# Two attention MoE layers, the first dilated, then a state-space and pooling layer

A Trainium2 kernel in raw Bass, and a series of changes to it. Each change is traced through the code, then its result is given.

Each engine has a `Lane` that records its instructions in program order, counts its completions on one semaphore, and inserts waits on marks given as `after`; the lanes are played inside one block at the end. Weight units stream through a ring of six slots; all but the `w_ada` units are split into a high and a low part by ScalarE and VectorE and feed TensorE, whose sums in eight PSUM banks are read out by ScalarE and VectorE. `Rotation` hands out tiles and banks together with the marks of their last users. In attention, the stages of one pair and group are interleaved with the projections of the next, and the list `deferred` holds the merge over three dilation groups. Most large intermediates are views of one SBUF arena, so the marks alone keep their uses apart.

## The inputs

The reference program's inputs, by name, type and shape:

~~~text
x: float32 [1, 512, 1024]
c: float32 [1, 1024]
w_ada: float32 [2, 1024, 6144]
b_ada: float32 [2, 6144]
norm_mix: float32 [2, 1024]
norm_ffn: float32 [2, 1024]
rel_bias: float32 [32, 48]
a_w_in: float32 [1, 1024, 9216]
a_w_out: float32 [1, 1024, 1024]
a_q_norm: float32 [1, 64]
a_k_norm: float32 [1, 64]
b_w_in: float32 [1, 1024, 3088]
b_f_bias: float32 [1, 16]
b_w_out: float32 [1, 1024, 1024]
b_q_norm: float32 [1, 64]
b_k_norm: float32 [1, 64]
router_group_w: float32 [2, 1024, 4]
router_group_b: float32 [2, 4]
router_expert_w: float32 [2, 1024, 16]
router_expert_b: float32 [2, 16]
w_gate: float32 [2, 16, 1024, 256]
w_up: float32 [2, 16, 1024, 256]
w_down: float32 [2, 16, 256, 1024]
norm_g_2: float32 [1, 1024]
w_in_2: float32 [1, 1024, 4096]
b_in_2: float32 [1, 4096]
ssm_log_dt_2: float32 [1, 32]
ssm_lam_re_2: float32 [1, 32, 64]
ssm_lam_im_2: float32 [1, 32, 64]
ssm_b_re_2: float32 [1, 32, 64, 16]
ssm_b_im_2: float32 [1, 32, 64, 16]
ssm_c_re_2: float32 [1, 32, 16, 64]
ssm_c_im_2: float32 [1, 32, 16, 64]
ssm_d_2: float32 [1, 512]
ssm_w_glu_2: float32 [1, 512, 512]
ssm_b_glu_2: float32 [1, 512]
pool_w_2: float32 [1, 4, 128, 128]
pool_scale_2: float32 [1, 512]
w_branch_a_2: float32 [1, 512, 1024]
w_branch_b_2: float32 [1, 512, 1024]
w_out_2: float32 [1, 1024, 1024]
final_norm_g_2: float32 [1024]
~~~

## The kernel

This version passes the check below. Parts that the changes do not touch are left out, as marked.

~~~python
from contextlib import ExitStack
import numpy as np
import concourse.bass as bass
from concourse import mybir
F32 = mybir.dt.float32
F32R = mybir.dt.float32r
ALU = mybir.AluOpType
ACT = mybir.ActivationFunctionType
AX = mybir.AxisListType.X
P = 128
SEQ = 512
D = 1024
KT = D // P
TB = SEQ // P
HD = 64
HEADS = D // HD
PAIRS = HEADS // 2
GROUPS = 3
DILATION = (1, 4, 16)
N_EXP = 16
EPG = 4
FF = D // 4
EPS = 1e-6
NEG = -1.0e30
UNIT = KT * P
SLOTS = 6
SPLITS = 3
ARENA = 23616
DIAG = (384, 256, 64)
DIAG_AT = (0, 384, 640)
SSM_W = 512
SG = 32
SC = 16
SP_ = 64
ST = SG * SP_ // P
CH = 8
NCH = SEQ // CH
ADA_AFTER = ((1, 1, 0), (2, 1, 1), (2, 1, 1))
POOL_WINDOWS = (2, 4, 8, 16)
COLS = {}
def _columns():
    at = 0
    for name, width in (("norm_mix", 16), ("norm_ffn", 16), ("c", 8), ("b_ada", 96), ("gains", 4),
                        ("f_bias", 1), ("norm_g", 8), ("b_in", 32), ("lam_re", ST), ("lam_im", ST),
                        ("log_dt", ST), ("ssm_d", 4), ("b_glu", 4), ("pool_scale", 4),
                        ("final_g", 8)):
        COLS[name] = (at, at + width)
        at += width
    return at
N_COLS = _columns()
# ... lines 51 to 61 left out
        def expert(e):
            return [(f"w_{x}{layer}", 2 * e + n) for n in range(2) for x in ("gate", "up")]
# ... lines 64 to 78 left out
class Lane:
    def __init__(self, sem):
        self.sem, self.count, self.steps, self.reached = sem, 0, [], {}
    def wait(self, marks):
        for mark in marks:
# ... lines 84 to 86 left out
            if self.reached.get(sem.name, 0) < value:
                self.reached[sem.name] = value
                self.steps.append((None, (sem, value), {}, None))
    def do(self, instruction, *args, after=(), signal=True, **kw):
        self.wait(after)
        if not signal:
            self.steps.append((instruction, args, kw, None))
            return None
        self.count += 1
        self.steps.append((instruction, args, kw, (self.sem, 1)))
        return (self.sem, self.count)
    def last(self):
        return (self.sem, self.count) if self.count else None
    def play(self, engine):
        for instruction, args, kw, inc in self.steps:
            if instruction is None:
                engine.wait_ge(args[0], args[1])
            elif inc is None:
                instruction(*args, **kw)
            else:
                instruction(*args, **kw).then_inc(*inc)
class Rotation:
    def __init__(self, tiles):
        self.tiles, self.users, self.n = tiles, [[] for _ in tiles], -1
    def take(self):
        self.n += 1
        i = self.n % len(self.tiles)
        users, self.users[i] = self.users[i], []
        return i, self.tiles[i], users
    def used(self, i, *marks):
        self.users[i] += marks
def build(nc, a, out):
    ctx = ExitStack()
    with ctx:
        def sb(name, shape, dt=F32):
            return ctx.enter_context(nc.sbuf_tensor(name, shape, dt))
        def sem(name):
            return ctx.enter_context(nc.semaphore(name))
        bank = [ctx.enter_context(nc.psum_tensor(f"bank{i}", [P, 512], F32)) for i in range(8)]
        pe, act, dve, pool = (Lane(sem(f"{n}_done")) for n in ("pe", "act", "dve", "pool"))
        sp = Lane(sem("sp_unused"))
        V, S, T, G = nc.vector, nc.scalar, nc.tensor, nc.gpsimd
        dma_count = {}
        def dma(lane, engine, dst, src, s, after=()):
            lane.wait(after)
            dma_count[s.name] = dma_count.get(s.name, 0) + 16
            lane.steps.append((engine.dma_start, (dst, src), {}, (s, 16)))
            return (s, dma_count[s.name])
        def everything():
            return [lane.last() for lane in (pe, act, dve, pool)]
        def phase():
            marks = everything()
            for lane in (pe, act, dve, pool):
                lane.wait(marks)
# ... lines 141 to 174 left out
        def cut(at, shape):
            n = int(np.prod(shape))
            assert at + n <= ARENA, (at, n)
            names = "abcd"[:len(shape)]
            v = arena[:, at:at + n]
            if len(shape) > 1:
                v = v.rearrange(f"p ({' '.join(names)}) -> p {' '.join(names)}",
                                **{k: s for k, s in zip(names, shape)})
            return v
        def col(name, i=0, n=1):
            return cols[:, COLS[name][0] + i:COLS[name][0] + i + n]
        s_cols, s_const, s_x, s_bias, s_scratch, s_out = (sem(n) for n in (
            "columns_loaded", "constants_loaded", "x_loaded", "bias_rows", "scratch_moved", "out_stored"))
        cols_in = dma(sp, nc.sync, cols[:, :], a["cols"], s_cols)
        for dst, src in ((ident, "ident"), (halves, "halves")):
            const_in = dma(pool, G, dst[:, :], a[src], s_const)
        x_in = dma(act, S, x[:, :, :], a["x"], s_x)
        slots = Rotation([ring[:, i, :] for i in range(SLOTS)])
        order = weight_order()
        loaded, splits = [], []
        high_free = [[] for _ in range(SPLITS)]
        def is_ada(n):
            return order[n][0].startswith("w_ada")
        def load_next():
            assert len(loaded) < SLOTS or len(loaded) - SLOTS in consumed
            name, unit = order[len(loaded)]
            i, tile, users = slots.take()
            loaded.append((i, tile, dma(sp, nc.sync, tile, a[name][unit], slot_sem[i], users)))
        def load_ahead():
            while len(loaded) - SLOTS in consumed and len(loaded) < len(order):
                load_next()
        consumed = set()
        split_n = [0, 0]
        def split_next():
            n = split_n[0]
            while n < len(order) and is_ada(n):
                splits.append(None)
                n += 1
            split_n[0] = n + 1
            if n >= len(order):
                return
            while len(loaded) <= n:
                load_next()
            i, tile, arrived = loaded[n]
            j = split_n[1] % SPLITS
            split_n[1] += 1
            high, low = w_high[:, j, :], w_low[:, j, :]
            m = act.do(S.activation, high, tile, ACT.Copy, after=[arrived, *high_free[j]])
            m = dve.do(V.tensor_tensor, low, tile, high.bitcast(F32), sub, after=[m, *high_free[j]])
            high_free[j] = []
            slots.used(i, m)
            consumed.add(n)
            splits.append((j, high, low, m))
        used_n = [0]
        def next_unit(name, unit):
            n = used_n[0]
            assert order[n] == (name, unit), (order[n], name, unit)
            used_n[0] += 1
            return n
        def matmuls(steps, after):
            pe.wait(after)
            for n, (o, w, m, start, stop) in enumerate(steps):
                mark = pe.do(T.matmul, o, w, m, start=start, stop=stop, signal=n == len(steps) - 1)
            return mark
# ... lines 239 to 243 left out
        class Unit:
            def __init__(self, name, unit, ahead=2):
# ... lines 246 to 252 left out
                self.low = low.rearrange("p (k n) -> p k n", n=P)
            def times(self, o, moving, after=(), cols=range(KT), first=True, last=True, final=True):
                pe.wait([self.ready, *after])
                steps = []
# ... lines 257 to 267 left out
        def linear(name, unit, moving, o, after):
            return Unit(name, unit).times(o, moving, after)
        def halve(value, high, low, after, dst_free=(), engine=None):
            m = act.do(S.activation, high, value, ACT.Copy, after=[*after, *dst_free])
            lane, e = engine or (dve, V)
            return lane.do(e.tensor_tensor, low, value, high.bitcast(F32), sub, after=[m, *dst_free])
        eps_set = dve.do(V.memset, eps[:, :], EPS)
        ones_set = dve.do(V.memset, ones[:, :], 1.0)
        e1 = act.do(S.activation, ada_in[:, :], col("c", 0, KT), ACT.Exp, scale=-1.0, after=[cols_in])
        e2 = dve.do(V.tensor_scalar, ada_in[:, :], ada_in[:, :], 1.0, None, add, after=[e1, cols_in])
        e3 = dve.do(V.reciprocal, ada_in[:, :], ada_in[:, :], after=[e2])
        ada_ready = dve.do(V.tensor_tensor, ada_in[:, :], ada_in[:, :], col("c", 0, KT), mul, after=[e3])
        for i in range(4):
            gain_ready = dve.do(V.tensor_scalar, gain[:, i:i + 1], col("gains", i),
                                HD ** -0.5 if i % 2 == 0 else 1.0, None, mul)
        ada_prod = Rotation([cut(22016, [UNIT])])
        first_prod = Rotation([cut(UNIT * i, [UNIT]) for i in range(3)])
        ada_sum = Rotation([sb(f"ada_sum{i}", [P, P]) for i in range(2)])
        def ada_unit(layer, unit, banks, products=ada_prod, multiplier=(pool, G)):
            n = next_unit(f"w_ada{layer}", unit)
            while len(loaded) <= n:
                load_next()
            while len(splits) <= n:
                splits.append(None)
                split_n[0] = len(splits)
            i, tile, arrived = loaded[n]
            pi, prod, pu = products.take()
            lane, e = multiplier
            m = lane.do(e.tensor_tensor, prod.rearrange("p (k n) -> p k n", n=P),
                        tile.rearrange("p (k n) -> p k n", n=P),
                        ada_in[:, :].unsqueeze(2).broadcast_to([P, KT, P]), mul,
                        after=[arrived, ada_ready, *pu])
            slots.used(i, m)
            consumed.add(n)
            si, part, su = ada_sum.take()
            m = dve.do(V.tensor_reduce, part[:, :], prod.rearrange("p (k n) -> p n k", n=P), AX, add,
                       after=[m, *su])
            products.used(pi, m)
            ada_pending.append((layer, unit, banks, si, part, m))
        ada_pending = []
        def ada_finish(keep=0):
            if len(ada_pending) <= keep:
                return None
            bi, b, users = ada_pending[0][2].take()
            todo, ada_pending[:] = ada_pending[:len(ada_pending) - keep], ada_pending[len(ada_pending) - keep:]
            for n, (layer, unit, banks, si, part, m) in enumerate(todo):
                done = matmuls([(b[:, n:n + 1], part[:, :], ones[:, 0:1], True, True)], [m, ones_set, *users])
                ada_sum.used(si, done)
            for n, (layer, unit, banks, si, part, m) in enumerate(todo):
                mark = dve.do(V.tensor_tensor, mod[:, layer, unit:unit + 1], b[:, n:n + 1],
                              col("b_ada", 48 * layer + unit), add, after=[done])
            todo[0][2].used(bi, mark)
            return mark
        def inverse_root(width, summed):
            logged = act.do(S.activation, rs[:, :], bank[2][:, :], ACT.Ln, bias=eps[:, :],
                            scale=1.0 / width, after=[summed, eps_set, *rs_free])
            norm_free[:] = [logged]
            return act.do(S.activation, rs[:, :], rs[:, :], ACT.Exp, scale=-0.5, after=[logged])
        def ln_and_exp():
            act.do(S.preload_act_table_set, "natural_log_exp_and_others", signal=False)
        class Norm:
            def __init__(self):
                self.waiting, self.n = None, 0
            def feed(self, k, mark):
                i, tile, users = sq.take()
                squared = act.do(S.activation, tile[:, :], x[:, k, :], ACT.Square, after=[mark, *users])
                self.sum_up()
                self.waiting = (i, tile, squared)
            def sum_up(self):
                if self.waiting:
                    i, tile, squared = self.waiting
                    self.summed = matmuls([(bank[2][:, :], ones[:, :], tile[:, :], self.n == 0,
                                            self.n == KT - 1)], [squared, ones_set, *norm_free])
                    sq.used(i, self.summed)
                    self.n += 1
                    self.waiting = None
            def scale(self):
                ln_and_exp()
                self.sum_up()
                assert self.n == KT
                return inverse_root(D, self.summed)
            def apply(self, weight, shift, after, h_free=()):
                while split_n[1] - sum(x is not None for x in splits[:used_n[0]]) < 2:
                    split_next()
                inverse = self.scale()
                found, scaled = [], []
                def scale_tile(k):
                    i, v, users = vals.take()
                    m = dve.do(V.scalar_tensor_tensor, v[:, :], x[:, k, :], weight(k), rs[:, :],
                               mul, mul, after=[inverse, *after, *users])
                    rs_free[:] = [m]
                    scaled.append((i, v, m))
                scale_tile(0)
                for k in range(KT):
                    if k + 1 < KT:
                        scale_tile(k + 1)
                    i, v, m = scaled[k]
                    if shift is None:
                        m = halve(v[:, :], h_high[:, k, :], h_low[:, k, :], [m], h_free)
                    else:
                        m = act.do(S.activation, h_high[:, k, :], v[:, :], ACT.Identity, bias=shift(k),
                                   after=[m, *h_free])
                        m = dve.do(V.scalar_tensor_tensor, h_low[:, k, :], v[:, :], shift(k),
                                   h_high[:, k, :].bitcast(F32), add, sub, after=[m, *h_free])
                    vals.used(i, m)
                    found.append((h_high[:, k, :], h_low[:, k, :], m))
                return found
        norm_free, rs_free = [], []
        def modulated(layer, half, norm, sums, after):
            sc = mod[:, layer, 24 * half + 8:24 * half + 16]
            m = dve.do(V.scalar_tensor_tensor, scale_in[:, :], sc, 1.0, col(norm, 8 * layer, 8),
                       add, mul, after=after)
            return sums.apply(lambda k: scale_in[:, k:k + 1],
                              lambda k: mod[:, layer, 24 * half + k:24 * half + k + 1], [m, *after])
        QK = [cut(at, [4, SEQ]) for at in (0, 2048)]
        prob = Rotation([cut(4096 + 512 * i, [SEQ]) for i in range(4)])
# ... lines 384 to 387 left out
        O = cut(14848, [2, GROUPS, SEQ])
# ... lines 389 to 407 left out
            def __init__(self, layer, g, f, side, banks, h_in):
                self.layer, self.g, self.f, self.side = layer, g, f, side
                self.banks, self.h_in, self.ready, self.pending = banks, h_in, [], []
                self.unit = self.bank = None
# ... lines 412 to 448 left out
        def attention(layer, g, f, side, proj):
# ... lines 450 to 535 left out
            def values(c, hh):
# ... lines 537 to 546 left out
                if c == len(chunks) - 1 and hh == 1:
# ... lines 548 to 552 left out
                    o_done[g] = mark
            def widen(src):
                vi, v, vu = vals.take()
                wide = dve.do(V.tensor_copy, v[:, :].rearrange("p (t h n) -> p t h n", t=TB, h=2),
                              src[:, g, 2 * f:2 * f + 2, :].rearrange("p h t -> p t h").unsqueeze(3)
                              .broadcast_to([P, TB, 2, HD]), after=[stats_done[0], *vu])
                return vi, v, wide
            def spread(widened, dst):
                vi, v, wide = widened
                i, b, users = tr_banks.take()
                done = matmuls([(b[:, P * t:P * t + P], v[:, P * t:P * t + P], ident[:, :], True, True)
                                for t in range(TB)], [wide, *users])
                vals.used(vi, done)
                if dst is None:
                    return i, b, done
                m = act.do(S.activation, grouped(dst, g), straight(b[:, :], g), ACT.Copy,
                           after=[done, *rows_free])
                tr_banks.used(i, m)
                return m
            widened = []
            def widen_all():
                if layer == 1:
                    d = stat_d[:, g, 2 * f:2 * f + 2, :]
                    stats_done[0] = dve.do(V.reciprocal, d, d, after=stats_done)
                widened.extend(widen(src) for src in ((stat_m, stat_d) if layer == 0 else (stat_d,)))
            def rows():
                if layer == 0:
                    row_marks.append(spread(widened[0], m_rows[:, g, :]))
                    row_marks.append(spread(widened[1], d_rows[:, g, :]))
                    return
                i, b, done = spread(widened[0], None)
                m = dve.do(V.tensor_tensor, mixed[:, f, :], mixed[:, f, :], b[:, :], mul,
                           after=[done, o_done[0]])
                tr_banks.used(i, m)
                mixed_done.append(m)
            def merge():
                if layer == 1 or g < GROUPS - 1:
                    return
                marks, row_marks[:] = list(row_marks), []
                top, part = merge_tmp[:, 0, :], merge_tmp[:, 1, :]
                def step(*args, after=()):
                    return dve.do(V.tensor_tensor, *args, after=[dve.last(), *after])
                step(top, m_rows[:, 0, :], m_rows[:, 1, :], ALU.max, after=[*marks, *rows_free])
                step(top, top, m_rows[:, 2, :], ALU.max)
                for j in range(GROUPS):
                    m = step(m_rows[:, j, :], m_rows[:, j, :], top, sub)
                def exponentials():
                    for j in range(GROUPS):
                        e = act.do(S.activation, m_rows[:, j, :], m_rows[:, j, :], ACT.Exp, after=[m])
                    deferred.append(lambda: combine(e))
                def combine(e):
                    for j in range(GROUPS):
                        dst = top if j == 0 else part
                        pool.do(G.tensor_tensor, dst, O[:, f % 2, j, :], m_rows[:, j, :], mul,
                                after=[pool.last(), e, m, o_marks[j]])
                        if j:
                            added = pool.do(G.tensor_tensor, top, top, part, add, after=[pool.last()])
                    for j in range(GROUPS):
                        step(d_rows[:, j, :], d_rows[:, j, :], m_rows[:, j, :], mul, after=[e])
                        if j:
                            step(d_rows[:, 0, :], d_rows[:, 0, :], d_rows[:, j, :], add)
                    dve.do(V.reciprocal, d_rows[:, 0, 0:256], d_rows[:, 0, 0:256], after=[dve.last()])
                    deferred.append(lambda: divide(added))
                def divide(added):
                    dve.do(V.reciprocal, d_rows[:, 0, 256:], d_rows[:, 0, 256:])
                    m = step(mixed[:, f, :], top, d_rows[:, 0, :], mul, after=[added])
                    rows_free[:] = [m]
                    o_free[f % 2] = [m]
                    mixed_done.append(m)
                o_marks = dict(o_done)
                deferred.append(exponentials)
            stages = [[] for _ in range(6)]
            n = len(chunks)
            gap = 1 if n == 3 else 2
            for at in range(6):
                for c, step in ((at - gap - 1, values), (at - gap, turn), (at - 1, powers), (at, logits)):
                    if 0 <= c < n:
                        for hh in range(2):
# ... lines 631 to 643 left out
        def attend(layer, todo, h_in, extra):
            ln_and_exp()
            stages = []
            for n, (g, f) in enumerate([*todo, (None, None)]):
                if g is None:
                    mixed_in = []
                    ada_finish()
                    def mixed_halves(pairs):
                        for k in pairs:
                            m = halve(mixed[:, k, :], h_high[:, k, :], h_low[:, k, :],
                                      [mixed_done[k], projected])
                            mixed_in.append((h_high[:, k, :], h_low[:, k, :], m))
                    started = []
                    def start_unit(n, part):
                        if part == 0:
                            started.append((Unit(f"w_out{layer}", n, 2 - n), *proj_banks.take()))
                        unit, bi, b, users = started[n]
                        cols_ = range(4) if part == 0 else range(4, KT - 1)
                        unit.times(b[:, :], lambda k: mixed_in[cols_[k]], users, cols_, part == 0,
                                   False, False)
                    projected = pe.last()
                    mixed_halves(range(PAIRS - 1))
                    for n, stage in enumerate(stages):
                        for step in stage:
                            step()
                        if n < 4:
                            start_unit(n // 2, n % 2)
                    while deferred:
                        deferred.pop(0)()
                    mixed_halves([PAIRS - 1])
                    mixed_done.clear()
                    return lambda k: mixed_in[k], started
                proj = Projector(layer, g, f, n % 2, proj_banks, h_in)
                for c in range(3):
                    proj.half(c, 0)
                    if stages:
                        for step in stages.pop(0):
                            step()
                    for finish in proj.pending:
                        finish()
                    proj.pending = []
                    proj.half(c, 1)
                    extra(n, c)
                    if deferred:
                        deferred.pop(0)()
                    if stages:
                        for step in stages.pop(0):
                            step()
                assert not stages
                for finish in proj.pending:
                    finish()
                stages = attention(layer, g, f, n % 2, proj)
        def project_out(name, x_gate, src, banks, started=()):
            sums = Norm()
            for n in range(KT):
                if n < len(started):
                    unit, i, b, users = started[n]
                    done = unit.times(b[:, :], lambda k: src(KT - 1), [], [KT - 1], first=False)
                else:
                    i, b, users = banks.take()
                    done = linear(name, n, src, b[:, :], users)
                if x_gate is None:
                    m = dve.do(V.tensor_tensor, x[:, n, :], x[:, n, :], b[:, :], add, after=[done])
                else:
                    m = dve.do(V.scalar_tensor_tensor, x[:, n, :], b[:, :], x_gate(n), x[:, n, :], mul,
                               add, after=[done])
                if n >= len(started):
                    banks.used(i, m)
                sums.feed(n, m)
            return sums
# ... lines 714 to 724 left out
        flat = diag_dram.tensor
        def load_bias(f):
            def diagonals(at, rows, width):
                return bass.AP(flat, at + 2 * f * 704, [[1, rows], [704, 2], [1, width]])
            ti, tile, after = bias2.take()
            dma(act, S, tile[:, :, 0:256], diagonals(DIAG_AT[0], P, 256), s_table, [stored, cleared, *after])
            m = dma(act, S, tile[:, :, 256:384], diagonals(DIAG_AT[1], P, P), s_table)
            for q in range(4):
                m = dma(act, S, tile[32 * q:32 * q + 32, :, 480 - 32 * q:512 - 32 * q],
                        diagonals(DIAG_AT[2], 32, 32), s_table)
            pair_bias[f] = (ti, tile, m)
        s_table = sem("bias_tile_loaded")
        sums = Norm()
        for n in range(16):
            ada_unit(0, n, proj_banks, first_prod, (pool, G) if n % 3 == 0 else (dve, V))
            if n >= KT:
                sums.feed(n - KT, x_in)
            mod_ready = ada_finish(0 if n == 15 else 1) or None
        for g in range(GROUPS):
            w = slice(DIAG_AT[g], DIAG_AT[g] + DIAG[g])
            done = matmuls([(bank[3 + g][0:16, 0:DIAG[g]], rel[:, 16 * g:16 * g + 16], onehot[:, w],
                             True, True)], [bias_in])
            diag_done = dve.do(V.tensor_tensor, diag[:, w], bank[3 + g][0:16, 0:DIAG[g]], masked[:, w],
                               add, after=[done, bias_in])
        stored = dma(pool, G, diag_dram, diag, s_bias, [diag_done])
        h_in = modulated(0, 0, "norm_mix", sums, [mod_ready])
        load_bias(0)
        ada_left = [(0, n) for n in range(16, 48)] + [(1, n) for n in range(48)]
        def more_ada(n, c):
            ada_finish()
            for _ in range(min(ADA_AFTER[n % GROUPS][c], len(ada_left))):
                ada_unit(*ada_left.pop(0), proj_banks)
        src, started = attend(0, [(g, f) for f in range(PAIRS) for g in range(GROUPS)], h_in, more_ada)
        attended = everything()
        sums = project_out("w_out0", lambda n: mod[:, 0, 16 + n:17 + n], src, Rotation(but01), started)
        w_router_high = sb("w_router_high", [P, KT, 20], F32R)
        w_router_low = sb("w_router_low", [P, KT, 20], F32R)
        moe_done = []
        def moe(layer, sums, beside=lambda turn_, banks: None):
            at = 0
            router_w = cut(at, [KT, 20])
# ... lines 766 to 795 left out
            def b3(v, n=4):
                return v.unsqueeze(2).broadcast_to([P, TB, n])
            def d(fn, *args, after=(), **kw):
                return dve.do(fn, *args, after=[dve.last(), *after], **kw)
            def route(logits_in):
# ... lines 801 to 839 left out
            def gate_rows():
                done = transposes([(bank[3][0:16, P * t:P * t + P], gates[:, t, :]) for t in range(TB)],
                                  [gates_ready[0]])
                rows[0] = act.do(S.activation, gate_t, bank[3][0:16, :], ACT.Copy, after=[done])
# ... lines 844 to 977 left out
        lre, lim = col("lam_re", 0, ST), col("lam_im", 0, ST)
        def c(fn, *args, after=(), **kw):
            return dve.do(fn, *args, after=[dve.last(), *after], **kw)
        def cmul(out_re, out_im, xre, xim, yre, yim, t1, t2):
# ... lines 982 to 987 left out
        def over_c(v):
            return v.unsqueeze(2).broadcast_to([P, ST, SC])
# ... lines 990 to 997 left out
        MAGIC = 1.5 * 2.0 ** 23
# ... lines 999 to 1002 left out
        PI = float(np.nextafter(np.float32(np.pi), np.float32(0)))
# ... lines 1004 to 1012 left out
        def sine():
            m = reduced_angle(0.0, 0.0)
            ssm["sin"] = act.do(S.activation, par["sin"], par["r"], ACT.Sin, after=[m])
        def cosine():
            dve.wait([ssm["sin"]])
            m = reduced_angle(0.25, np.pi / 2)
            ssm["cos"] = act.do(S.activation, par["cos"], par["r"], ACT.Sin, after=[m])
# ... lines 1020 to 1036 left out
        def power(n):
            cmul(pw_re[:, n, :], pw_im[:, n, :], pw_re[:, n - 1, :], pw_im[:, n - 1, :],
                 par["are"], par["aim"], par["t1"], par["t2"])
        def input_weights():
            dve.wait([ssm["in"]])
            cmul(bb_re, bb_im, over_c(par["cre"]), over_c(par["cim"]), bre_t, bim_t, t16a, t16b)
# ... lines 1043 to 1057 left out
        def delayed_inputs(n):
            ssm["ba"] = cmul(ba_re[:, :, CH - 1 - n, :], ba_im[:, :, CH - 1 - n, :],
                             over_c(pw_re[:, n, :]), over_c(pw_im[:, n, :]), bb_re, bb_im, t16a, t16b)
# ... lines 1061 to 1120 left out
        taps_stored = ssm["taps"]
        def project_in(n, dst, func, permuted=False, after=()):
            i, b, users = banks2.take()
            done = linear("w_in2", n, lambda k: h_in[k], b[:, :], users)
            src = b[:, :]
            if permuted:
                src = src.rearrange("p (c i) -> p i c", i=CH)
                dst = dst.rearrange("p (i c) -> p i c", i=CH)
            m = act.do(S.activation, dst, src, func, bias=col("b_in", n), after=[done, *after])
            banks2.used(i, m)
            return m
# ... lines 1132 to 1134 left out
        for n in range(4):
            ua_in.append(project_in(n, ua[:, n, :], ACT.Identity, True, [taps_stored]))
            src, dst = ((ba_re, bt_re), (ba_im, bt_im))[n // 2]
            for q in (8 * (n % 2), 8 * (n % 2) + 4):
                i, b, users = r.take()
                turned = transposes([(b[:, P * j:P * j + P],
                                      src[:, q + j, :, :].rearrange("p n c -> p (n c)"))
                                     for j in range(4)], [ssm["ba"], *users])
                m = act.do(S.activation, dst[:, q:q + 4, :].rearrange("p s n -> p (s n)"), b[:, :],
                           ACT.Copy, after=[turned])
                r.used(i, m)
        bt_in = m
        u_dram = a["u_scratch"]
        stored = dma(act, S, u_dram, ua.rearrange("p t (i c) -> p t i c", i=CH), s_u, ua_in)
        view = u_dram.rearrange("(e c) t i n -> i c t e n", c=SC)
        load_ahead()
        for i in range(CH):
            for t in range(4):
                u_in = dma(sp, nc.sync, u_chunks[SC * i:SC * i + SC, 8 * t:8 * t + 8, :], view[i][:, t], s_u,
                           [stored, turned])
        c(V.memset, rot_re[:, :, 0], 1.0, after=[turned])
        c(V.memset, rot_im[:, :, 0], 0.0)
        n, step_ = 1, squared[-1]
        alt = [(par["cre"], par["cim"]), (par["nre"], par["den"])]
        za_in = []
        while n < NCH:
            bc = [v.unsqueeze(2).broadcast_to([P, ST, n]) for v in step_]
            cmul(rot_re[:, :, n:2 * n], rot_im[:, :, n:2 * n], rot_re[:, :, 0:n], rot_im[:, :, 0:n],
                 bc[0], bc[1], tw1[:, :, 0:n], tw2[:, :, 0:n])
            nxt = alt[0] if step_[0] is not alt[0][0] else alt[1]
            cmul(nxt[0], nxt[1], step_[0], step_[1], step_[0], step_[1], par["t1"], par["t2"])
            step_ = nxt
# ... lines 1167 to 1172 left out
        for dst, turned_b in ((w_re, bt_re), (w_im, bt_im)):
            for q in range(4):
# ... lines 1175 to 1183 left out
                r.used(bi, w_done)
        norm_free[:] = [w_done]
        toep_clear = pool.do(G.memset, toep, 0.0, after=[done])
        for i in range(CH):
            toep_in = dma(pool, G, toep[SC * i:SC * i + SC, :, SC * i:P],
                          tap_dram[:, :, 0:P - SC * i], s_taps, [taps_stored, toep_clear])
        edge_in = dma(pool, G, edge[:, :, :], a["edge"], s_edge)
        zb, zb_users, zb_in = [], [], []
        for rotation in (sq, sq, vals, vals):
            i, tile, users = rotation.take()
            zb.append(tile[:, :])
            zb_users.append((rotation, i, users))
        def gate_in(t):
            zb_in.append(project_in(12 + t, zb[t], ACT.Identity, after=zb_users[t][2]))
        c(V.tensor_tensor, tw1, w_re, rot_re, mul, after=[w_done])
        c(V.tensor_tensor, tw2, w_im, rot_im, mul)
# ... lines 1200 to 1214 left out
        L = NCH - 1
# ... lines 1216 to 1218 left out
        for half in range(2):
            for e in range(2):
                bi, b, users = r.take()
                steps = []
                for s_ in range(8):
# ... lines 1224 to 1230 left out
                    steps.append((o, ca_im[rows, sx, 1:, :].rearrange("p n c -> p (n c)"),
                                  s_im[rows, sx, :], False, True))
                done = matmuls(steps, [s_done, toep_in, u_in, *users])
                y_out = act.do(S.activation, y_sb[:, 16 * half + e:16 * half + 16:2, :],
                               b[:, :].rearrange("p (s n) -> p s n", s=8), ACT.Copy, after=[done])
                r.used(bi, y_out)
        norm_free[:] = [y_out]
        y_dram = a["y_scratch"]
        stored = dma(act, S, y_dram, y_sb, s_y, [y_out])
        yv = y_dram.rearrange("(i c) (t e) n -> t e c i n", c=SC, e=8)
        load_ahead()
        for t in range(4):
            for e in range(8):
                y_in = dma(sp, nc.sync, ya[SC * e:SC * e + SC, t, :].rearrange("p (i n) -> p i n", i=CH),
                           yv[t, e], s_y, [stored])
        pool_in = dma(pool, G, pool_w, a["pool_w"], s_pool, [done])
        ub_in = [project_in(8 + n, ub[:, n, :], ACT.Identity, after=[s_done]) for n in range(4)]
        def window_means(gi):
            win, cur, span, flip = POOL_WINDOWS[gi], ub[:, gi, :], 1, 0
            while span < win:
                dst = (win_a, win_b)[flip]
                c(V.tensor_tensor, dst[:, span:], cur[:, span:], cur[:, 0:SEQ - span], add,
                  after=[ub_in[gi], y_out])
                c(V.tensor_copy, dst[:, 0:span], cur[:, 0:span])
                cur, span, flip = dst, 2 * span, 1 - flip
            c(V.tensor_tensor, cur[:, 0:16], cur[:, 0:16], edge[:, gi, :], mul, after=[edge_in])
            return c(V.scalar_tensor_tensor, tc_[:, gi, :], cur, 1.0 / win, ub[:, gi, :], mul, sub)
        pooled = []
        for n in range(4):
            ga_in = project_in(16 + n, ga[:, n, :], ACT.Sigmoid)
            pooled.append(window_means(n))
        def gelu(t):
            c(V.scalar_tensor_tensor, ya[:, t, :], ua[:, t, :], col("ssm_d", t), ya[:, t, :], mul, add,
              after=[y_in])
            c(V.tensor_tensor, ta[:, t, :], ya[:, t, :], ya[:, t, :], mul)
            c(V.tensor_tensor, ta[:, t, :], ta[:, t, :], ya[:, t, :], mul)
            m = c(V.scalar_tensor_tensor, ta[:, t, :], ta[:, t, :], 0.044715, ya[:, t, :], mul, add)
            return act.do(S.activation, ta[:, t, :], ta[:, t, :], ACT.Tanh,
                          scale=float(np.sqrt(2 / np.pi)), after=[m])
        def gelu_end(t, m):
            c(V.tensor_scalar, ta[:, t, :], ta[:, t, :], 1.0, 0.5, add, mul, after=[m])
            m = c(V.tensor_tensor, ya[:, t, :], ta[:, t, :], ya[:, t, :], mul)
            return (ya_high[:, t, :], ya_low[:, t, :],
                    halve(ya[:, t, :], ya_high[:, t, :], ya_low[:, t, :], [m, pooled[-1]]))
        ya_in, tanh_done = [], None
        for n in range(4):
            if n:
                ya_in.append(gelu_end(n - 1, tanh_done))
            ga_in = project_in(20 + n, ga[:, 4 + n, :], ACT.Sigmoid)
            tanh_done = gelu(n)
        ya_in.append(gelu_end(3, tanh_done))
        gb_in = project_in(24, gb[:, 0, :], ACT.Sigmoid)
        gb_in = project_in(25, gb[:, 1, :], ACT.Sigmoid)
        glu = []
        for u in range(2):
            unit = Unit("w_glu", u)
            for j in range(2):
                i, b, users = banks2.take()
                done = unit.times(b[:, :], lambda k: ya_in[k], users, range(4 * j, 4 * j + 4),
                                  final=j == 1)
                m = act.do(S.activation, ta[:, 2 * u + j, :], b[:, :], ACT.Sigmoid,
                           bias=col("b_glu", 2 * u + j), after=[done])
                banks2.used(i, m)
                glu.append(m)
        glu_read = done
        def mixed_pool(gi):
            i, b, users = banks2.take()
            done = matmuls([(b[:, :], pool_w[:, gi, :], tc_[:, gi, :], True, True)],
# ... lines 1299 to 1353 left out
        for k in range(KT):
            m = dve.do(V.scalar_tensor_tensor, x[:, k, :], x[:, k, :], col("final_g", k), rs[:, :],
                       mul, mul, after=[inverse])
            stored = dma(act, S, out[:, k, :], x[:, k, :], s_out, [m])
        act.wait([stored, x_in])
        block = ctx.enter_context(nc.Block())
        @block.sync
        def _(engine):
            sp.play(engine)
        @block.tensor
        def _(engine):
            pe.play(engine)
        @block.scalar
        def _(engine):
            act.play(engine)
        @block.vector
        def _(engine):
            dve.play(engine)
        @block.gpsimd
        def _(engine):
            pool.play(engine)
def bucket_rows():
    onehot = np.zeros((32, 704), np.float32)
    masked = np.zeros((16, 704), np.float32)
    for g, r in enumerate(DILATION):
        for j in range(DIAG[g]):
            dist = j - (31 if g == 2 else 127)
            if 0 <= dist <= P:
                d = dist * r
                if d < 16:
                    b = d
                else:
                    b = 16 + int(np.float32(np.log(np.float32(d) / np.float32(16)))
                                 / np.float32(np.log(2048 / 16)) * np.float32(16))
                onehot[min(b, 31), DIAG_AT[g] + j] = 1
            else:
                masked[:, DIAG_AT[g] + j] = NEG
    return onehot, masked
def units(w, k=KT):
    n = w.shape[1] // P
    return np.ascontiguousarray(w.reshape(k, P, n, P).transpose(2, 1, 0, 3)).reshape(n, P, k * P)
def half_units(w):
    n = w.shape[1] // (2 * P)
    return np.ascontiguousarray(w.reshape(4, P, n, 2, P).transpose(2, 1, 3, 0, 4)).reshape(n, P, UNIT)
def columns(v):
    return np.ascontiguousarray(v.reshape(-1, P).T)
def kernel(**inputs):
# ... lines 1401 to 1407 left out
    def gains(name):
        return np.concatenate([i[name][0], i[name][0]]).reshape(P, 1)
# ... lines 1410 to 1417 left out
        "pool_scale": columns(i["pool_scale_2"]), "final_g": columns(i["final_norm_g_2"]),
    }
    arr["cols"] = np.concatenate([packed[name] for name in COLS], axis=1)
    same = np.arange(P) // HD
    arr["ident"] = np.eye(P, dtype=np.float32)
    arr["halves"] = (same[:, None] == same[None, :]).astype(np.float32)
    arr["onehot"], arr["masked"] = bucket_rows()
    arr["rel_bias"] = i["rel_bias"]
    arr["first"] = np.tile(np.array([4, 3, 2, 1], np.float32), (P, 1))
    edge = np.ones((P, 4, 16), np.float32)
    for n, win in enumerate(POOL_WINDOWS):
        for t in range(16):
            edge[:, n, t] = win / min(t + 1, win)
    arr["edge"] = edge
    for layer in range(2):
        arr[f"w_ada{layer}"] = units(i["w_ada"][layer])
        wg, wu = i["w_gate"][layer], i["w_up"][layer]
        arr[f"w_gate{layer}"] = np.concatenate([units(wg[e]) for e in range(N_EXP)])
# ... lines 1436 to 1441 left out
        arr[f"b_router{layer}"] = np.tile(br, (P, 1))
# ... lines 1443 to 1461 left out
    for name, v in arr.items():
        fed[f"in_{name}"] = v
        aps[name] = nc.dram_tensor(f"in_{name}", v.shape, F32, kind="ExternalInput").ap()
    for name, shape in (("diag_scratch", [16, 704]), ("tap_scratch", [SC, SG, P]),
                        ("u_scratch", [P, 4, CH, NCH]), ("y_scratch", [P, SG, NCH])):
        aps[name] = nc.dram_tensor(name, shape, F32, kind="Internal").ap()
    out = nc.dram_tensor("out", [P, KT, SEQ], F32, kind="ExternalOutput").ap()
# ... lines 1469 to 1473 left out
~~~

## The check

Each version is built for the chip and then run in the instruction-level simulator with its race detector on. The run must end, and the outputs must be finite and agree with the reference within bounds. A version can fail by a data race (a PSUM bank conflict among them), a semaphore race, a deadlock, NaN or inf, wrong values, a read of memory that it has not written, or a refusal by the build. The simulator fills memory that was never written with NaN and refuses most reads of bytes that still belong to an earlier tile.

## Change 1, to the kernel above

~~~diff
--- before.py
+++ after.py
@@ -337,31 +337,26 @@
                 if self.waiting:
                     i, tile, squared = self.waiting
                     self.summed = matmuls([(bank[2][:, :], ones[:, :], tile[:, :], self.n == 0,
-                                            self.n == KT - 1)], [squared, ones_set, *norm_free])
+                                            self.n == KT - 1)], [squared, const_in, *norm_free])
                     sq.used(i, self.summed)
                     self.n += 1
                     self.waiting = None
             def scale(self):
-                ln_and_exp()
                 self.sum_up()
                 assert self.n == KT
-                return inverse_root(D, self.summed)
+                rooted = act.do(S.activation, rs[:, :], bank[2][:, :], ACT.Sqrt, bias=eps[:, :],
+                                scale=1.0 / D, after=[self.summed, eps_set, *rs_free])
+                norm_free[:] = [rooted]
+                return dve.do(V.reciprocal, rs[:, :], rs[:, :], after=[rooted])
             def apply(self, weight, shift, after, h_free=()):
+                inverse = self.scale()
                 while split_n[1] - sum(x is not None for x in splits[:used_n[0]]) < 2:
                     split_next()
-                inverse = self.scale()
-                found, scaled = [], []
-                def scale_tile(k):
+                found = []
+                for k in range(KT):
                     i, v, users = vals.take()
                     m = dve.do(V.scalar_tensor_tensor, v[:, :], x[:, k, :], weight(k), rs[:, :],
                                mul, mul, after=[inverse, *after, *users])
-                    rs_free[:] = [m]
-                    scaled.append((i, v, m))
-                scale_tile(0)
-                for k in range(KT):
-                    if k + 1 < KT:
-                        scale_tile(k + 1)
-                    i, v, m = scaled[k]
                     if shift is None:
                         m = halve(v[:, :], h_high[:, k, :], h_low[:, k, :], [m], h_free)
                     else:
~~~

The change computes the inverse root in `Norm.scale` with `Sqrt` and a reciprocal, makes `sum_up` wait on `const_in`, and drops the look-ahead and the `rs_free` update in `apply`. Two things are to be checked: whether the memset of `ones` is complete before `sum_up`'s matmuls read it, and whether each `Sqrt` writes `rs` only after the previous norm's last read of it.

`ones_set` marks VectorE's memset, while `const_in` counts only the loads of `ident` and `halves`. In the loop over 16 values of `n`, `ada_finish(1)` at n = 1 queues a matmul on TensorE with `[m, ones_set, *users]`. `feed` starts at n = 8 and holds one tile back, so `sum_up` issues its first matmul at n = 9. The wait on `ones_set` stands earlier in the same queue, so the memset is complete.

`apply` leaves no mark in `rs_free`; its reads of `rs` are `scalar_tensor_tensor` on VectorE. The next `Sqrt` waits on `self.summed`, behind eight `Square`s. In `project_out` each `Square` waits on VectorE's write of `x[:, n, :]`, queued after those reads, and the Trainium skill ("PSUM — Partial Sum Buffer") calls VectorE's queue strict FIFO. After a MoE, `x` is made from `h` tiles, each of which waits on its product with `rs`. So `Sqrt` follows the last read. The reciprocal waits on `rooted`, the products on `inverse`.

Verdict: it passes the check.

Result: the version passed the check.

## Change 2, on top of change 1

~~~diff
--- before.py
+++ after.py
@@ -186,7 +186,7 @@
         s_cols, s_const, s_x, s_bias, s_scratch, s_out = (sem(n) for n in (
             "columns_loaded", "constants_loaded", "x_loaded", "bias_rows", "scratch_moved", "out_stored"))
         cols_in = dma(sp, nc.sync, cols[:, :], a["cols"], s_cols)
-        for dst, src in ((ident, "ident"), (halves, "halves")):
+        for dst, src in ((ident, "ident"), (halves, "halves"), (ones, "ones")):
             const_in = dma(pool, G, dst[:, :], a[src], s_const)
         x_in = dma(act, S, x[:, :, :], a["x"], s_x)
         slots = Rotation([ring[:, i, :] for i in range(SLOTS)])
@@ -272,7 +272,6 @@
             lane, e = engine or (dve, V)
             return lane.do(e.tensor_tensor, low, value, high.bitcast(F32), sub, after=[m, *dst_free])
         eps_set = dve.do(V.memset, eps[:, :], EPS)
-        ones_set = dve.do(V.memset, ones[:, :], 1.0)
         e1 = act.do(S.activation, ada_in[:, :], col("c", 0, KT), ACT.Exp, scale=-1.0, after=[cols_in])
         e2 = dve.do(V.tensor_scalar, ada_in[:, :], ada_in[:, :], 1.0, None, add, after=[e1, cols_in])
         e3 = dve.do(V.reciprocal, ada_in[:, :], ada_in[:, :], after=[e2])
@@ -311,7 +310,7 @@
             bi, b, users = ada_pending[0][2].take()
             todo, ada_pending[:] = ada_pending[:len(ada_pending) - keep], ada_pending[len(ada_pending) - keep:]
             for n, (layer, unit, banks, si, part, m) in enumerate(todo):
-                done = matmuls([(b[:, n:n + 1], part[:, :], ones[:, 0:1], True, True)], [m, ones_set, *users])
+                done = matmuls([(b[:, n:n + 1], part[:, :], ones[:, 0:1], True, True)], [m, const_in, *users])
                 ada_sum.used(si, done)
             for n, (layer, unit, banks, si, part, m) in enumerate(todo):
                 mark = dve.do(V.tensor_tensor, mod[:, layer, unit:unit + 1], b[:, n:n + 1],
@@ -366,6 +365,7 @@
                                    h_high[:, k, :].bitcast(F32), add, sub, after=[m, *h_free])
                     vals.used(i, m)
                     found.append((h_high[:, k, :], h_low[:, k, :], m))
+                rs_free[:] = [m]
                 return found
         norm_free, rs_free = [], []
         def modulated(layer, half, norm, sums, after):
@@ -566,9 +566,6 @@
                 return m
             widened = []
             def widen_all():
-                if layer == 1:
-                    d = stat_d[:, g, 2 * f:2 * f + 2, :]
-                    stats_done[0] = dve.do(V.reciprocal, d, d, after=stats_done)
                 widened.extend(widen(src) for src in ((stat_m, stat_d) if layer == 0 else (stat_d,)))
             def rows():
                 if layer == 0:
@@ -576,9 +573,12 @@
                     row_marks.append(spread(widened[1], d_rows[:, g, :]))
                     return
                 i, b, done = spread(widened[0], None)
-                m = dve.do(V.tensor_tensor, mixed[:, f, :], mixed[:, f, :], b[:, :], mul,
-                           after=[done, o_done[0]])
+                vi, inverse, vu = vals.take()
+                m = dve.do(V.reciprocal, inverse[:, :], b[:, :], after=[done, *vu])
                 tr_banks.used(i, m)
+                m = dve.do(V.tensor_tensor, mixed[:, f, :], mixed[:, f, :], inverse[:, :], mul,
+                           after=[m, o_done[0]])
+                vals.used(vi, m)
                 mixed_done.append(m)
             def merge():
                 if layer == 1 or g < GROUPS - 1:
@@ -597,20 +597,16 @@
                     deferred.append(lambda: combine(e))
                 def combine(e):
                     for j in range(GROUPS):
-                        dst = top if j == 0 else part
-                        pool.do(G.tensor_tensor, dst, O[:, f % 2, j, :], m_rows[:, j, :], mul,
-                                after=[pool.last(), e, m, o_marks[j]])
-                        if j:
-                            added = pool.do(G.tensor_tensor, top, top, part, add, after=[pool.last()])
-                    for j in range(GROUPS):
                         step(d_rows[:, j, :], d_rows[:, j, :], m_rows[:, j, :], mul, after=[e])
                         if j:
                             step(d_rows[:, 0, :], d_rows[:, 0, :], d_rows[:, j, :], add)
-                    dve.do(V.reciprocal, d_rows[:, 0, 0:256], d_rows[:, 0, 0:256], after=[dve.last()])
-                    deferred.append(lambda: divide(added))
-                def divide(added):
-                    dve.do(V.reciprocal, d_rows[:, 0, 256:], d_rows[:, 0, 256:])
-                    m = step(mixed[:, f, :], top, d_rows[:, 0, :], mul, after=[added])
+                    dve.do(V.reciprocal, d_rows[:, 0, :], d_rows[:, 0, :], after=[dve.last()])
+                    for j in range(GROUPS):
+                        dst = top if j == 0 else part
+                        step(dst, O[:, f % 2, j, :], m_rows[:, j, :], mul, after=[o_marks[j]])
+                        if j:
+                            step(top, top, part, add)
+                    m = step(mixed[:, f, :], top, d_rows[:, 0, :], mul)
                     rows_free[:] = [m]
                     o_free[f % 2] = [m]
                     mixed_done.append(m)
@@ -742,8 +738,8 @@
             diag_done = dve.do(V.tensor_tensor, diag[:, w], bank[3 + g][0:16, 0:DIAG[g]], masked[:, w],
                                add, after=[done, bias_in])
         stored = dma(pool, G, diag_dram, diag, s_bias, [diag_done])
+        load_bias(0)
         h_in = modulated(0, 0, "norm_mix", sums, [mod_ready])
-        load_bias(0)
         ada_left = [(0, n) for n in range(16, 48)] + [(1, n) for n in range(48)]
         def more_ada(n, c):
             ada_finish()
@@ -1416,6 +1412,7 @@
     same = np.arange(P) // HD
     arr["ident"] = np.eye(P, dtype=np.float32)
     arr["halves"] = (same[:, None] == same[None, :]).astype(np.float32)
+    arr["ones"] = np.ones((P, P), np.float32)
     arr["onehot"], arr["masked"] = bucket_rows()
     arr["rel_bias"] = i["rel_bias"]
     arr["first"] = np.tile(np.array([4, 3, 2, 1], np.float32), (P, 1))
~~~

The change loads `ones` by DMA, issues `load_bias(0)` earlier, inverts layer 1's denominators after `spread`, moves `combine`'s products to VectorE, and sets `rs_free` at the end of `apply`. Two things are to be checked: whether every matmul that reads `ones` waits for its load on `s_const`, and whether `combine`'s products read `m_rows` and `O` only after their writers finish.

`const_in` is assigned by each of three loads on `s_const`, so its last value is 3 × 16 = 48. That count is reached only when `ident`, `halves` and `ones` have all landed; the Trainium skill ("DMA: Bandwidth & Descriptors") says that only the full count means this. Both printed readers of `ones` carry the mark: `ada_finish` with `[m, const_in, *users]` and `sum_up` with `[squared, const_in, *norm_free]`. The first such wait, at n = 1, also holds back all that TensorE runs later.

`combine` now runs through `step`, which waits on `dve.last()`. Its first product, on `d_rows[:, 0, :]`, adds `e`, the mark of the third `Exp`; ScalarE ran the other two before it. The products into `top` and `part` come later on the same queue, so `m_rows` is final, and each adds `o_marks[j]` for group j's `O`.

In layer 1, `rows` inverts the bank after `done` and multiplies `mixed` after that mark and `o_done[0]`, so each denominator is inverted once.

Verdict: it passes the check.

Result: the version passed the check.

## Change 3, on top of change 2

~~~diff
--- before.py
+++ after.py
@@ -365,7 +365,6 @@
                                    h_high[:, k, :].bitcast(F32), add, sub, after=[m, *h_free])
                     vals.used(i, m)
                     found.append((h_high[:, k, :], h_low[:, k, :], m))
-                rs_free[:] = [m]
                 return found
         norm_free, rs_free = [], []
         def modulated(layer, half, norm, sums, after):
@@ -597,16 +596,19 @@
                     deferred.append(lambda: combine(e))
                 def combine(e):
                     for j in range(GROUPS):
+                        dst = top if j == 0 else part
+                        pool.do(G.tensor_tensor, dst, O[:, f % 2, j, :], m_rows[:, j, :], mul,
+                                after=[pool.last(), e, m, o_marks[j]])
+                        if j:
+                            added = pool.do(G.tensor_tensor, top, top, part, add, after=[pool.last()])
+                    for j in range(GROUPS):
                         step(d_rows[:, j, :], d_rows[:, j, :], m_rows[:, j, :], mul, after=[e])
                         if j:
                             step(d_rows[:, 0, :], d_rows[:, 0, :], d_rows[:, j, :], add)
                     dve.do(V.reciprocal, d_rows[:, 0, :], d_rows[:, 0, :], after=[dve.last()])
-                    for j in range(GROUPS):
-                        dst = top if j == 0 else part
-                        step(dst, O[:, f % 2, j, :], m_rows[:, j, :], mul, after=[o_marks[j]])
-                        if j:
-                            step(top, top, part, add)
-                    m = step(mixed[:, f, :], top, d_rows[:, 0, :], mul)
+                    deferred.append(lambda: divide(added))
+                def divide(added):
+                    m = step(mixed[:, f, :], top, d_rows[:, 0, :], mul, after=[added])
                     rows_free[:] = [m]
                     o_free[f % 2] = [m]
                     mixed_done.append(m)
~~~

The change removes the `rs_free` update from `apply`, moves `combine`'s products and sums over `O` to GpSimd, and defers the final multiplication to `divide`. Two things are to be checked: whether a later norm's write of `rs` is ordered after the last read of it in `apply`, and whether `top`, `part` and `d_rows` stay ordered between GpSimd and VectorE until `divide` has read them.

The reads of `rs` in `apply` are eight `scalar_tensor_tensor` on VectorE, which leave no mark in `rs_free`. The next `Sqrt` waits on `self.summed`, whose matmuls wait on the `Square`s, each behind the mark of a new `x` tile. In `project_out` that mark is a VectorE instruction queued after the reads; in a MoE, `x` comes from `h` tiles that each waited on their product with `rs`. The write of `rs` follows the reads.

In `merge`, VectorE uses `top` up to its third subtraction, marked `m`. GpSimd's products wait on `e`, `m` and `o_marks[j]`, so they overwrite `top` after those reads, and each GpSimd step waits on `pool.last()`. In `combine` only VectorE touches `d_rows`, chained by `dve.last()`. `divide` waits on `dve.last()` and on `added`, the second sum into `top`, so both operands are final.

`rows_free` and `o_free` take `divide`'s mark, which through `added` covers GpSimd's reads of `m_rows` and `O`. The links `exponentials`, `combine`, `divide` number three, as in the kernel above, so both lists change at the same pops.

Verdict: it passes the check.

Result: the version passed the check.

## Change 4, to the kernel above

~~~diff
--- before.py
+++ after.py
@@ -371,6 +371,7 @@
                                    h_high[:, k, :].bitcast(F32), add, sub, after=[m, *h_free])
                     vals.used(i, m)
                     found.append((h_high[:, k, :], h_low[:, k, :], m))
+                rs_free[:] = [m]
                 return found
         norm_free, rs_free = [], []
         def modulated(layer, half, norm, sums, after):
@@ -571,9 +572,6 @@
                 return m
             widened = []
             def widen_all():
-                if layer == 1:
-                    d = stat_d[:, g, 2 * f:2 * f + 2, :]
-                    stats_done[0] = dve.do(V.reciprocal, d, d, after=stats_done)
                 widened.extend(widen(src) for src in ((stat_m, stat_d) if layer == 0 else (stat_d,)))
             def rows():
                 if layer == 0:
~~~

The change sets `rs_free` to the last mark of `apply` and removes layer 1's reciprocal of `stat_d` from `widen_all`. Two things are to be checked: whether the mark left in `rs_free` covers every read of `rs` in `apply`, and whether the factor by which `rows` multiplies `mixed` in layer 1 is the inverse of the softmax denominator.

In `apply`, `rs` is read by `scale_tile(0)` to `scale_tile(7)` on VectorE; the last is issued in the pass k = 6. After the loop `m` is the mark of the write of `h_low[:, 7, :]`, also on VectorE and queued behind all eight reads. Its count therefore includes them, and `rs_free` covers every read.

In layer 1, `widen_all` now copies `stat_d` as it stands, spread over `[P, TB, 2, HD]`, and `spread` turns it through `ident` into the bank `b`. `rows` then runs `mixed[:, f, :]` times `b[:, :]` with `mul`. The only inverse on that path was `V.reciprocal` on `stat_d[:, g, 2 * f:2 * f + 2, :]`. `merge` has reciprocals of `d_rows`, but it returns at once when `layer == 1`.

With d the sum of a row's exponentials, `mixed` should be multiplied by 1/d and is multiplied by d, so each row is off by d². The waits on `stats_done[0]`, `done` and `o_done[0]` still stand, so nothing races, but `project_out` adds the wrongly scaled rows into `x`.

Verdict: it gives wrong values.

Result: the version gave wrong values.

~~~text
output 0 (1, 512, 1024): relative error 4.442e-01 (under 2e-2 is asked for); farthest at (0, 333, 86): -2.2190160751342773 for 1.9941202402114868
~~~
